# A change to a kernel

A Trainium2 kernel in Tile. Each change is traced through the code before it is run; then its result is given, and at the end why.

## The inputs

From the reference program:

~~~python
D_MODEL = 1024
BATCH = 1
SEQ = 1024
DEPTH = 1
GRID_W = 64
N_ATT_HEADS = 8
ATT_HEAD_DIM = 64
D_ATT = N_ATT_HEADS * ATT_HEAD_DIM
WIN_H_MAX = 8
WIN_W = 16
Q_BLOCK_W = 16
KV_BLOCK_W = Q_BLOCK_W + WIN_W
N_COL_BLOCKS = GRID_W // Q_BLOCK_W
D_REC = D_MODEL
N_REC_BLOCKS = 16
REC_BLOCK = D_REC // N_REC_BLOCKS
CONV_W = 4
LRU_C = 8.0
N_DIR = 2
D_FF = 4 * D_MODEL
EPS = 1e-6
D_IN = 3 * D_ATT + 2 * D_REC + 2 * D_MODEL
SPLITS = [int(v) for v in np.cumsum([D_ATT, D_ATT, D_ATT, D_REC, D_REC, D_MODEL])]
kernel_name = "hybrid_natten_rglru_gated_encoder"
_drawn_inputs = setup_inputs
def setup_inputs(seed: int = 0) -> dict:
    key = jax.random.key(seed)
    ks = jax.random.split(key, 20)
    f32 = jnp.float32
    nrm = lambda k, shape, fan_in: jax.random.normal(k, shape, f32) * (fan_in ** -0.5)
    x = jax.random.normal(ks[0], (BATCH, SEQ, D_MODEL), f32)
    ln1_g = 1.0 + 0.05 * jax.random.normal(ks[1], (DEPTH, D_MODEL), f32)
    w_in = nrm(ks[2], (DEPTH, D_MODEL, D_IN), D_MODEL)
    b_in = 0.02 * jax.random.normal(ks[3], (DEPTH, D_IN), f32)
    rpb = 0.02 * jax.random.normal(ks[4], (DEPTH, N_ATT_HEADS, 2 * WIN_H_MAX - 1, 2 * WIN_W - 1), f32)
    w_att_o = nrm(ks[5], (DEPTH, D_ATT, D_MODEL), D_ATT)
    conv_w = nrm(ks[6], (DEPTH, CONV_W, D_REC), CONV_W)
    conv_b = 0.02 * jax.random.normal(ks[7], (DEPTH, D_REC), f32)
    w_rg_a = nrm(ks[8], (DEPTH, N_DIR, N_REC_BLOCKS, REC_BLOCK, REC_BLOCK), REC_BLOCK)
    b_rg_a = 0.02 * jax.random.normal(ks[9], (DEPTH, N_DIR, D_REC), f32)
    w_rg_i = nrm(ks[10], (DEPTH, N_DIR, N_REC_BLOCKS, REC_BLOCK, REC_BLOCK), REC_BLOCK)
    b_rg_i = 0.02 * jax.random.normal(ks[11], (DEPTH, N_DIR, D_REC), f32)
    a_c = jax.random.uniform(ks[12], (DEPTH, N_DIR, D_REC), f32, 0.9, 0.999)
    a0 = a_c ** (1.0 / LRU_C)
    lru_lambda = jnp.log(a0) - jnp.log1p(-a0)
    w_rec_o = nrm(ks[13], (DEPTH, D_REC, D_MODEL), D_REC)
    w_out = nrm(ks[14], (DEPTH, D_MODEL, D_MODEL), D_MODEL)
    ln2_g = 1.0 + 0.05 * jax.random.normal(ks[15], (DEPTH, D_MODEL), f32)
    w_ff1 = nrm(ks[16], (DEPTH, D_MODEL, D_FF), D_MODEL)
    w_ff2 = nrm(ks[17], (DEPTH, D_FF, D_MODEL), D_FF)
    lnf_g = 1.0 + 0.05 * jax.random.normal(ks[18], (D_MODEL,), f32)
    return {"x": x, "ln1_g": ln1_g, "w_in": w_in, "b_in": b_in, "rpb": rpb,
            "w_att_o": w_att_o, "conv_w": conv_w, "conv_b": conv_b,
            "w_rg_a": w_rg_a, "b_rg_a": b_rg_a, "w_rg_i": w_rg_i, "b_rg_i": b_rg_i,
            "lru_lambda": lru_lambda, "w_rec_o": w_rec_o, "w_out": w_out,
            "ln2_g": ln2_g, "w_ff1": w_ff1, "w_ff2": w_ff2, "lnf_g": lnf_g}
def setup_inputs(seed=0):
    import zlib
    import numpy as np
    out = dict(_drawn_inputs(seed))
    spreads = {}
    factors = {'rpb': 37.053, 'b_rg_a': 34.065, 'b_rg_i': 25.203}
    for name, (base, spread) in spreads.items():
        noise = np.random.default_rng([zlib.crc32(name.encode()), seed]).standard_normal(out[name].shape)
        drawn = base * np.exp(spread * noise) if base else spread * noise
        out[name] = __import__('jax').numpy.asarray(drawn.astype(out[name].dtype))
    for name, factor in factors.items():
        out[name] = (out[name] * factor).astype(out[name].dtype)
    return out
~~~

## The kernel

This version passes the check below. Parts that the changes do not touch are left out, as marked.

~~~python
import numpy as np
import concourse.bass as bass
from concourse import mybir
from concourse.masks import make_identity
F32 = mybir.dt.float32
F32R = mybir.dt.float32r
AF = mybir.ActivationFunctionType
ALU = mybir.AluOpType
AX = mybir.AxisListType
P = 128
S = 1024
D = 1024
KD = 8
# ... lines 14 to 21 left out
for _name, _w in (("g1", 8), ("g2", 8), ("bq", 4), ("bk", 4), ("bu", 8), ("by", 8),
                  ("bga", 8), ("bgr", 8), ("cw", 32), ("cb", 8), ("ba", 16), ("bi", 16), ("lam", 16)):
    PC[_name] = _n
    _n += _w
NPRM = _n
ROW_START = [min(max(r - 4, 0), 8) for r in range(16)]
COL_START = [0, 8, 24, 32]
BASE = [0, 4]
def emit(tc, x, prm, wst, wv, wg, watt, wrec, wout, wff1, wff2, tb, bv, lnf, out):
    nc = tc.nc
    pe, act, dve, pool, sp = nc.tensor, nc.scalar, nc.vector, nc.gpsimd, nc.sync
    from contextlib import ExitStack
    with ExitStack() as ctx:
        cp = ctx.enter_context(tc.tile_pool(name="cp", bufs=1))
        tp = ctx.enter_context(tc.tile_pool(name="tp", bufs=NSLOT))
        bp = ctx.enter_context(tc.tile_pool(name="bp", bufs=2))
        ap = ctx.enter_context(tc.tile_pool(name="ap", bufs=7))
# ... lines 39 to 45 stand in the diff
            return f"{s}_{uid[0]}"
        def T(name, dt=F32, shape=(P, 1024)):
            return tp.tile(list(shape), dt, tag="t", name=nm(name))
        def T6(name, dt=F32, shape=(P, 1024)):
            return bp.tile(list(shape), dt, tag="b", name=nm(name))
        def A(name, dt=F32):
            return ap.tile([P, 384], dt, tag="a", name=nm(name))
        def s1(name):
            return sm.tile([P, 1], F32, tag="s", name=nm(name))
        def PM():
            return pm.tile([P, 1024], F32, tag="m", name=nm("pm"))
        def PA():
            return pa.tile([P, 512], F32, tag="p", name=nm("pa"))
        main = []
        side = []
        def M(fn):
            main.append(fn)
            return len(main) - 1
        def SD(pos, fn):
            side.append((pos, len(side), fn))
        class Obj:
            pass
# ... lines 68 to 81 stand in the diff
            SD(use - lead[0], dma)
            SD(use - lead[1], hi)
            SD(use - lead[2], lo)
            return o
        ident = cp.tile([P, P], F32, name="ident")
        pr = cp.tile([P, NPRM], F32, name="pr")
        bvb = cp.tile([P, 512], F32, name="bvb")
        epst = cp.tile([P, 1], F32, name="epst")
        bq8 = cp.tile([P, 4], F32, name="bq8")
        spp = cp.tile([P, 16], F32, name="spp")
        spn = cp.tile([P, 16], F32, name="spn")
        def col(name, j):
            c = PC[name] + j
            return pr[:, c:c + 1]
        make_identity(nc, ident)
        dve.memset(epst, EPS)
        sp.dma_start(pr, prm)
        def softplus():
            lam = pr[:, PC["lam"]:PC["lam"] + 16]
            t0 = cp.tile([P, 16], F32, name="sp0")
            t1 = cp.tile([P, 16], F32, name="sp1")
            t2 = cp.tile([P, 16], F32, name="sp2")
            t3 = cp.tile([P, 16], F32, name="sp3")
            dve.tensor_scalar(t0, lam, -1.0, None, ALU.mult)
            dve.tensor_tensor(t1, t0, lam, ALU.max)
            act.activation(t2, t1, AF.Exp, scale=-1.0)
            dve.tensor_scalar(t1, t2, 2.0, None, ALU.add)
# ... lines 109 to 112 left out
            for kk in range(8, -1, -1):
                dve.tensor_mul(t3, t3, t2)
                dve.tensor_scalar(t3, t3, 1.0 / (2 * kk + 1), None, ALU.add)
            dve.tensor_mul(t3, t3, t1)
            dve.tensor_scalar(t0, t0, 0.0, None, ALU.max)
            dve.scalar_tensor_tensor(t0, t3, 2.0, t0, ALU.mult, ALU.add)
# ... lines 119 to 130 stand in the diff
            dve.tensor_scalar(u, u, -0.5, 1.5, ALU.mult, ALU.add)
            dve.tensor_mul(r, r, u)
            return r
        class Half:
            def __init__(self, name):
                self.name = name
                self.t = {}
            def alloc(self, b):
                for part in ("h", "l"):
                    for kk in range(4):
                        self.t[part, b, kk] = T(self.name + part, F32R, (P, 2, 512))
            def at(self, part, k, a, n):
                return self.t[part, a // 512, k // 2][:, k % 2, a % 512:a % 512 + n]
        class Full:
            def __init__(self, objs):
                self.objs = objs
            def at(self, part, k, a, n):
                o = self.objs[k]
                return (o.hi if part == "h" else o.lo)[:, a:a + n]
        def put_T(objs, src, t, gname):
            for b in range(2):
                pt = PA()
                for c in range(4):
                    k = b * 4 + c
                    pe.transpose(pt[:, c * P:(c + 1) * P], src[:, k * P:(k + 1) * P], ident)
                for c in range(4):
                    k = b * 4 + c
                    g = col(gname, k)
                    pp = pt[:, c * P:(c + 1) * P]
                    hi = objs.at("h", k, t * P, P)
                    lo = objs.at("l", k, t * P, P)
                    act.activation(hi, pp, AF.Copy, scale=g)
                    dve.scalar_tensor_tensor(lo, pp, g, hi, ALU.mult, ALU.subtract)
        hT = Half("hT")
        xt = [None] * 8
# ... lines 166 to 178 stand in the diff
            wvj.append(o)
            def dma(i=i, o=o):
                o.st = T("ws", F32, (P, 2, 512))
                sp.dma_start(o.st, wv[i])
            def sp_(o=o):
                o.hi = T("wh", F32R, (P, 2, 512))
# ... lines 185 to 201 stand in the diff
                        o.ps = PM()
                    ps = o.ps[:, :512]
                    for k in (2 * q, 2 * q + 1):
                        w = wvj[q]
                        lh = hT.at("h", k, t * P, P)
                        ll = hT.at("l", k, t * P, P)
                        pe.matmul(ps, lh, w.hi[:, k % 2, :], start=(k == 0), stop=False)
                        pe.matmul(ps, lh, w.lo[:, k % 2, :], start=False, stop=False)
                        pe.matmul(ps, ll, w.hi[:, k % 2, :], start=False, stop=(k == 7))
                    if q == 3:
                        if t % 2 == 0:
                            vsb[t // 2] = T("v", F32, (P, 2, 512))
                        dve.tensor_add(vsb[t // 2][:, t % 2, :], ps, bvb)
                return run
# ... lines 216 to 218 left out
        V = [[None, None] for _ in range(4)]
        def gather_v(g):
            for b in range(2):
                V[g][b] = T("V", F32, (P, 2, 512))
            for n in range(4):
                for rr in range(4):
                    t = rr // 2
                    p0 = (rr % 2) * 64 + COL_START[n]
                    sp.dma_start(V[g][n // 2][rr * 32:(rr + 1) * 32, n % 2, :], vsb[g][p0:p0 + 32, t, :])
        for g in range(4):
            SD(8 * g + 9, lambda g=g: gather_v(g))
        def tprod(w, objs, kk=KD, wsel=None):
            o = Obj()
            for k in range(kk):
                def run(k=k):
                    if k == 0:
                        o.ps = PM()
                    wh = w.hi if wsel is None else w.hi[:, wsel]
                    wl = w.lo if wsel is None else w.lo[:, wsel]
                    for b in range(2):
                        c = slice(b * 512, (b + 1) * 512)
                        pe.matmul(o.ps[:, c], wh[:, k, :], objs.at("h", k, b * 512, 512), start=(k == 0), stop=False)
                    for b in range(2):
                        c = slice(b * 512, (b + 1) * 512)
                        pe.matmul(o.ps[:, c], wh[:, k, :], objs.at("l", k, b * 512, 512), start=False, stop=False)
                    for b in range(2):
                        c = slice(b * 512, (b + 1) * 512)
                        pe.matmul(o.ps[:, c], wl[:, k, :], objs.at("h", k, b * 512, 512), start=False, stop=(k == kk - 1))
                o.last = M(run)
            return o
        def here():
            return len(main)
# ... lines 251 to 253 left out
        kend = []
        for m in range(4):
            w = wjob(wst[m], (P, 8, P), here())
            o = tprod(w, hT)
            def evq(m=m, o=o):
                qT[m] = T("q")
                for hf in range(2):
                    c = slice(hf * 512, (hf + 1) * 512)
                    act.activation(qT[m][:, c].rearrange("p (n r c) -> p r n c", r=8, c=16),
                                   o.ps[:, c].rearrange("p (r n c) -> p r n c", n=4, c=16),
                                   AF.Identity, bias=bq8[:, m:m + 1], scale=0.125)
            SD(o.last + 0.1, evq)
            w = wjob(wst[4 + m], (P, 8, P), here())
            o = tprod(w, hT)
            def evk(m=m, o=o):
                kT[m] = T("k")
                act.activation(kT[m], o.ps, AF.Identity, bias=col("bk", m), scale=1.0)
            SD(o.last + 0.1, evk)
            kend.append(o.last)
        SD(kend[0] - 20, softplus)
        Bt = [None, None]
        def b_init():
            for hf in range(2):
                Bt[hf] = T6("B", F32, (P, 4, 384))
                pool.memset(Bt[hf], NEG)
        SD(-5, b_init)
        def b_load(h, hf):
            for r8 in range(8):
                r = hf * 8 + r8
                rs = ROW_START[r]
                d0 = (rs - r + 7) * 32
                c0 = (rs - BASE[hf]) * 32
                sp.dma_start(Bt[hf][r8 * 16:(r8 + 1) * 16, :, c0:c0 + 256],
                             tb[h, :, :, d0:d0 + 256].rearrange("n c f -> c n f"))
        tiles = []
        for m in range(4):
            i = 0
            for hd in range(2):
                for hf in range(2):
                    for n in range(4):
                        o = Obj()
                        o.m, o.hd, o.hf, o.n, o.pos = m, hd, hf, n, kend[m] + 2.5 + i
                        tiles.append(o)
                        i += 1
        def a_qk(o):
            q0 = o.hf * 512 + o.n * P
            qs = qT[o.m][o.hd * DH:(o.hd + 1) * DH, q0:q0 + P]
            k3 = kT[o.m][o.hd * DH:(o.hd + 1) * DH].rearrange("p (r c) -> p r c", c=GW)
            ps = PA()
            pe.matmul(ps[:, :384], qs, k3[:, BASE[o.hf]:BASE[o.hf] + 12, COL_START[o.n]:COL_START[o.n] + 32],
                      start=True, stop=True)
            o.t = A("t")
            o.mx = s1("mx")
            dve.tensor_tensor_reduce(out=o.t, in0=ps[:, :384], in1=Bt[o.hf][:, o.n, :], scale=-1.0,
                                     scalar=BIG, op0=ALU.add, op1=ALU.min, accum_out=o.mx)
            o.p = A("p")
            o.sum = s1("sum")
            act.activation(o.p, o.t, AF.Exp, bias=o.mx, scale=-1.0, accum_out=o.sum)
        def a_norm(o):
            r = s1("rs")
            dve.reciprocal(r, o.sum)
            dve.tensor_scalar(o.p, o.p, r, None, ALU.mult)
        def a_tr(o):
            pt = PA()
# ... lines 318 to 320 left out
            act.activation(o.pt, pt[:, :384], AF.Copy)
        avb = {}
        def a_av(o):
            if o.n == 0:
                avb[0] = PA()
            ps = avb[0]
            h = 2 * o.m + o.hd
            for b in range(3):
                g = b + o.hf
                pe.matmul(ps[o.hd * DH:(o.hd + 1) * DH, o.n * P:(o.n + 1) * P],
                          V[g][o.n // 2][:, o.n % 2, h * DH:(h + 1) * DH],
                          o.pt[:, b * P:(b + 1) * P], start=(b == 0), stop=(b == 2))
            if o.n == 3:
                if o.hd == 0 and o.hf == 0:
                    att[o.m] = T("att")
                dst = att[o.m][o.hd * DH:(o.hd + 1) * DH, o.hf * 512:(o.hf + 1) * 512]
                dve.tensor_copy(dst.rearrange("p (r n c) -> p r n c", n=4, c=16),
                                ps[o.hd * DH:(o.hd + 1) * DH, :].rearrange("p (n r c) -> p r n c", r=8, c=16))
        nt = len(tiles)
        for s in range(nt):
            o = tiles[s]
            if o.n == 0:
                h = 2 * o.m + o.hd
                if h == 0:
                    SD(o.pos - 12, lambda h=h, hf=o.hf: b_load(h, hf))
                else:
                    SD(tiles[s - 8].pos + 3.6, lambda h=h, hf=o.hf: b_load(h, hf))
            SD(o.pos, lambda o=o: a_qk(o))
            nxt = [tiles[s + d].pos if s + d < nt else tiles[-1].pos + (s + d - nt + 1) for d in range(4)]
            SD(nxt[1] + 0.1, lambda o=o: a_norm(o))
            SD(nxt[2] + 0.2, lambda o=o: a_tr(o))
            SD(nxt[3] + 0.3, lambda o=o: a_av(o))
# ... lines 353 to 372 stand in the diff
                    else:
# ... lines 374 to 438 stand in the diff
            aT[k].hi = T("ah", F32R)
            aT[k].lo = T("al", F32R)
            split(aT[k].hi, aT[k].lo, att[k])
        mt = [None] * 8
        for j in range(8):
            w = wjob(wst[24 + j], (P, 8, P), here())
            if j == 0:
                for k in range(4):
                    SD(here() + 2 + k, lambda k=k: att_split(k))
            o = tprod(w, hT)
            def evga(o=o, j=j):
                mt[j] = T("m")
                act.activation(mt[j], o.ps, AF.Sigmoid, bias=col("bga", j), scale=1.0)
            SD(o.last + 0.1, evga)
            if j % 2 == 0:
                wa = wjob(watt[j // 2], (P, 2, 4, P), here())
            o = tprod(wa, Full(aT), 4, j % 2)
            def evya(o=o, j=j):
                dve.tensor_mul(mt[j], o.ps, mt[j])
            SD(o.last + 0.1, evya)
        sg = [None] * 8
        for j in range(8):
            w = wjob(wst[32 + j], (P, 8, P), here())
            o = tprod(w, hT)
            def evgr(o=o, j=j):
                sg[j] = T6("sg") if j < 2 else T("sg")
                act.activation(sg[j], o.ps, AF.Sigmoid, bias=col("bgr", j), scale=1.0)
            SD(o.last + 0.1, evgr)
        RO = here()
        rT = [Obj() for _ in range(8)]
        def rec_split(k):
            rT[k].hi = T("rh", F32R)
            rT[k].lo = T("rl", F32R)
# ... lines 472 to 487 stand in the diff
        WO = here()
# ... lines 489 to 498 stand in the diff
        def wo_run(c, t, ks, o):
# ... lines 500 to 507 stand in the diff
                pe.matmul(o.ps, ll, w.hi[:, k % 2, :], start=False, stop=(k == 7))
# ... lines 509 to 525 stand in the diff
                    for t in ts_:
                        for ks in ((0, 1), (2, 3), (4, 5)):
                            M(lambda c=c, t=t, ks=ks, o=os_[t]: wo_run(c, t, ks, o))
                    for t in ts_:
                        i = M(lambda c=c, t=t, o=os_[t]: wo_run(c, t, (6, 7), o))
                        SD(i + 0.1, lambda c=c, t=t, o=os_[t]: wo_ev(c, t, o))
                else:
                    for t in ts_:
                        for ks in ((0, 1), (2, 3), (4, 5), (6, 7)):
                            i = M(lambda c=c, t=t, ks=ks, o=os_[t]: wo_run(c, t, ks, o))
                        SD(i + 0.1, lambda c=c, t=t, o=os_[t]: wo_ev(c, t, o))
                        if c == 1:
# ... lines 538 to 545 stand in the diff
            ws = [wjob(wff1[c], (P, 8, P), here() + 8 * i) for i, c in enumerate(cs)]
            os_ = [Obj() for _ in cs]
            def run(w, o, k, b):
                if k == 0 and b == 0:
                    o.ps = PM()
                cc = slice(b * 512, (b + 1) * 512)
                pe.matmul(o.ps[:, cc], w.hi[:, k, :], h2.at("h", k, b * 512, 512), start=(k == 0), stop=False)
                pe.matmul(o.ps[:, cc], w.hi[:, k, :], h2.at("l", k, b * 512, 512), start=False, stop=False)
                pe.matmul(o.ps[:, cc], w.lo[:, k, :], h2.at("h", k, b * 512, 512), start=False, stop=(k == 7))
            if len(cs) == 2:
                order = [(i, b) for b in range(2) for i in range(2)]
            else:
                order = [(0, 0), (0, 1)]
            for i, b in order:
                for k in range(0, 8, 2):
                    def two(i=i, b=b, k=k):
                        run(ws[i], os_[i], k, b)
                        run(ws[i], os_[i], k + 1, b)
                    last = M(two)
                if b == 1:
                    def ev(o=os_[i], c=cs[i]):
                        t = T("rl")
                        r = rr[c]
                        act.activation(t, o.ps, AF.Relu)
                        act.activation(t, t, AF.Square)
                        r.hi = T("fh", F32R)
                        r.lo = T("fl", F32R)
                        dve.tensor_copy(r.hi, t)
# ... lines 574 to 619 stand in the diff
            fn()
def pack(inp):
    f = np.ascontiguousarray
    w_in = inp["w_in"][0]
    def vec(v):
        return np.asarray(v).reshape(-1, P).T
# ... lines 626 to 630 left out
    prm = f(np.concatenate(cols, axis=1))
    def stat(w):
        k, m = w.shape[0] // P, w.shape[1] // P
        return w.reshape(k, P, m, P).transpose(2, 1, 0, 3)
    wst = f(stat(np.concatenate([w_in[:, 0:1024], w_in[:, 1536:5632]], axis=1)))
    wv = f(w_in[:, 1024:1536].reshape(4, 2, P, 512).transpose(0, 2, 1, 3))
    wg = np.zeros((4, P, 2, 4, P), np.float32)
    for ty, nme in enumerate(("w_rg_a", "w_rg_i")):
        w = inp[nme][0]
        for d in range(2):
            for j in range(8):
                for b in range(2):
                    wg[j // 2, b * 64:(b + 1) * 64, j % 2, ty * 2 + d, b * 64:(b + 1) * 64] = w[d, 2 * j + b]
# ... lines 644 to 646 left out
    wo = inp["w_out"][0]
    wout = f(wo.reshape(4, 2, P, 2, 512).transpose(3, 0, 2, 1, 4))
    wff1 = f(stat(inp["w_ff1"][0]))
    wff2 = f(inp["w_ff2"][0])
# ... lines 651 to 678 left out
~~~

## The check

Each version is built for the chip and then run in the instruction-level simulator with its race detector on. The run must end, and the outputs must be finite and agree with the reference within bounds. A version can fail by a data race, a semaphore race, a deadlock, NaN or inf, wrong values, a read of memory that it has not written, or a refusal by the build. The simulator fills memory that was never written with NaN and refuses most reads of bytes that still belong to an earlier tile. Tile gives a tile its slot at its first write; tiles of one tag take their slots in the order in which the code first writes them, while other ready work may be reordered; a deadlock over slots is found when the kernel is built.

## Change 1, to the kernel above

~~~diff
--- before.py
+++ after.py
@@ -39,7 +39,6 @@
         sm = ctx.enter_context(tc.tile_pool(name="sm", bufs=12))
         pm = ctx.enter_context(tc.tile_pool(name="pm", bufs=2, space=bass.MemoryType.PSUM))
         pa = ctx.enter_context(tc.tile_pool(name="pa", bufs=4, space=bass.MemoryType.PSUM))
-        ctx.enter_context(tc.manual_schedule())
         uid = [0]
         def nm(s):
             uid[0] += 1
@@ -68,14 +67,26 @@
         def split(dst_hi, dst_lo, src):
             act.activation(dst_hi, src, AF.Copy)
             dve.tensor_sub(dst_lo, src, dst_hi)
-        def wjob(src, shape, use, lead=(22.0, 9.3, 9.0)):
+        tab = [None]
+        def tact(*a, **kw):
+            if tab[0] is None:
+                i = act.activation(*a, **kw)
+            else:
+                with tc.issue_after(tab[0]):
+                    i = act.activation(*a, **kw)
+            tab[0] = i.ins if hasattr(i, "ins") else i
+            return i
+        def wjob(src, shape, use, lead=(22.0, 9.3, 9.0), on_dve=False):
             o = Obj()
             def dma():
                 o.st = T("ws", F32, shape)
                 sp.dma_start(o.st, src)
             def hi():
                 o.hi = T("wh", F32R, shape)
-                act.activation(o.hi, o.st, AF.Copy)
+                if on_dve:
+                    dve.tensor_copy(o.hi, o.st)
+                else:
+                    act.activation(o.hi, o.st, AF.Copy)
             def lo():
                 o.lo = T("wl", F32R, shape)
                 dve.tensor_sub(o.lo, o.st, o.hi)
@@ -119,12 +130,10 @@
             dve.tensor_scalar(spp, t0, 8.0, None, ALU.mult)
             dve.tensor_scalar(spn, t0, -8.0, None, ALU.mult)
             dve.tensor_scalar(bq8, pr[:, PC["bq"]:PC["bq"] + 4], 0.125, None, ALU.mult)
-        def rstd_chain(ss):
+        def rstd_chain(ss, s):
             a = s1("na")
-            s = s1("ns")
             r = s1("nr")
             u = s1("nu")
-            act.activation(s, ss, AF.Sqrt, bias=epst, scale=1.0 / D)
             dve.tensor_scalar(a, ss, 1.0 / D, EPS, ALU.mult, ALU.add)
             dve.reciprocal(r, s)
             dve.tensor_scalar(u, r, r, a, ALU.mult, ALU.mult)
@@ -166,13 +175,18 @@
         def load_x(t):
             xt[t] = T("x")
             sp.dma_start(xt[t], x[t * P:(t + 1) * P, :])
-        def norm1(t):
-            ss = s1("ss")
-            h = T("h")
-            act.activation(h, xt[t], AF.Square, accum_out=ss)
-            r = rstd_chain(ss)
-            dve.tensor_scalar(h, xt[t], r, None, ALU.mult)
-            xt[t] = h
+        nrm = [Obj() for _ in range(8)]
+        def norm1_a(t):
+            o = nrm[t]
+            o.ss = s1("ss")
+            o.h = T("h")
+            act.activation(o.h, xt[t], AF.Square, accum_out=o.ss)
+            o.s = s1("ns")
+            act.activation(o.s, o.ss, AF.Sqrt, bias=epst, scale=1.0 / D)
+        def norm1_b(t):
+            o = nrm[t]
+            r = rstd_chain(o.ss, o.s)
+            dve.tensor_scalar(o.h, xt[t], r, None, ALU.mult)
         wvj = []
         for i in range(4):
             o = Obj()
@@ -185,17 +199,19 @@
                 o.lo = T("wl", F32R, (P, 2, 512))
                 split(o.hi, o.lo, o.st)
             SD(-90 + i, dma)
-            SD(-7 + i, sp_)
+            SD((-9, -6, -2.4, -2.3)[i], sp_)
         SD(-99, lambda: load_x(0))
-        SD(-89.5, lambda: sp.dma_start(bvb, bv.unsqueeze(0).broadcast_to((P, 512))))
+        SD(-86.5, lambda: sp.dma_start(bvb, bv.unsqueeze(0).broadcast_to((P, 512))))
         for t in range(1, 8):
-            SD(-80 + t if t < 3 else 4 * (t - 3) - 6, lambda t=t: load_x(t))
+            SD((-89.5, -88.5, -86.8)[t - 1] if t < 4 else 4 * (t - 5) - 4, lambda t=t: load_x(t))
         SD(-20, lambda: hT.alloc(0))
         SD(10, lambda: hT.alloc(1))
+        for t in range(8):
+            SD(4 * (t - 3) + 1.5, lambda t=t: norm1_a(t))
+            SD(4 * (t - 2) + 2.5, lambda t=t: norm1_b(t))
+            SD(4 * (t - 1) + 0.5, lambda t=t: put_T(hT, nrm[t].h, t, "g1"))
         vsb = [None] * 4
         for t in range(8):
-            SD(4 * (t - 1) - 4.5, lambda t=t: norm1(t))
-            SD(4 * (t - 1) - 0.5, lambda t=t: put_T(hT, xt[t], t, "g1"))
             def vq(t=t, o=Obj()):
                 def run(q):
                     if q == 0:
@@ -353,20 +369,38 @@
         att_end = tiles[-1].pos + 3.5
         rec = [None] * 8
         wgj = [None] * 4
+        us, ys = {}, {}
+        def utask(j):
+            w = wjob(wst[8 + j], (P, 8, P), here(), (15.0, 8.3, 8.0), True)
+            us[j] = tprod(w, hT)
+        def ytask(j):
+            w = wjob(wst[16 + j], (P, 8, P), here(), (15.0, 8.3, 8.0), True)
+            ys[j] = o = tprod(w, hT)
+            def ev():
+                o.y = T("y")
+                dve.tensor_scalar(o.y, o.ps, col("by", j), None, ALU.add)
+            SD(o.last + 0.1, ev)
         for j in range(8):
-            U = here()
-            w = wjob(wst[8 + j], (P, 8, P), U)
-            ou = tprod(w, hT)
-            w = wjob(wst[16 + j], (P, 8, P), here())
-            oy = tprod(w, hT)
+            if j == 0:
+                utask(0)
+            U = us[j].last - 7
+            if j < 7:
+                utask(j + 1)
+            ytask(j)
+            ou, oy = us[j], ys[j]
             if j % 2 == 0:
-                wgj[j // 2] = wjob(wg[j // 2], (P, 2, 4, P), U + 12, (22.0, 7.3, 7.0))
+                wgj[j // 2] = wjob(wg[j // 2], (P, 2, 4, P), U + 11, (22.0, 6.3, 6.0), True)
             R = Obj()
-            def conv(R=R, ou=ou, j=j):
-                u = T("u")
-                R.uc = T("uc")
-                act.activation(u, ou.ps, AF.Identity, bias=col("bu", j), scale=1.0)
-                act.activation(R.uc, u, AF.Identity, bias=col("cb", j), scale=col("cw", 16 + j))
+            base = U + 7.1
+            def at(us, fn, base=base):
+                SD(base + us / 1.6, fn)
+            def uev(R=R, ou=ou, j=j):
+                R.u = T6("u")
+                act.activation(R.u, ou.ps, AF.Identity, bias=col("bu", j), scale=1.0)
+            def conv(R=R, j=j):
+                R.uc = T6("uc")
+                u = R.u
+                dve.tensor_scalar(R.uc, u, col("cw", 16 + j), col("cb", j), ALU.mult, ALU.add)
                 for jj, sh in ((0, -2), (1, -1), (3, 1)):
                     if sh < 0:
                         d_, s_ = slice(-sh, S), slice(0, S + sh)
@@ -374,65 +408,80 @@
                         d_, s_ = slice(0, S - sh), slice(sh, S)
                     dve.scalar_tensor_tensor(R.uc[:, d_], u[:, s_], col("cw", jj * 8 + j), R.uc[:, d_],
                                              ALU.mult, ALU.add)
-            SD(U + 7.1, conv)
             def ucs(R=R):
                 R.hi = T("uh", F32R)
                 R.lo = T("ul", F32R)
-                split(R.hi, R.lo, R.uc)
-            SD(U + 10, ucs)
+                dve.tensor_copy(R.hi, R.uc)
+                dve.tensor_sub(R.lo, R.uc, R.hi)
             R.g = {}
+            def gate_pe(ty, d, R=R, j=j):
+                w = wgj[j // 2]
+                wh = w.hi[:, j % 2, ty * 2 + d, :]
+                wl = w.lo[:, j % 2, ty * 2 + d, :]
+                pss = R.g[ty, d] = [PA(), PA()]
+                for b in range(2):
+                    pe.matmul(pss[b], wh, R.hi[:, b * 512:(b + 1) * 512], start=True, stop=False)
+                for b in range(2):
+                    pe.matmul(pss[b], wh, R.lo[:, b * 512:(b + 1) * 512], start=False, stop=False)
+                for b in range(2):
+                    pe.matmul(pss[b], wl, R.hi[:, b * 512:(b + 1) * 512], start=False, stop=True)
+            def gate_act(ty, d, R=R, j=j):
+                pss = R.g[ty, d]
+                g = R.g[ty, d] = T("g")
+                for b in range(2):
+                    tact(g[:, b * 512:(b + 1) * 512], pss[b], AF.Sigmoid,
+                                   bias=col("ba" if ty == 0 else "bi", d * 8 + j), scale=1.0)
+            def tanh(d, R=R, j=j):
+                R.th[d] = T("th")
+                tact(R.th[d], R.g[0, d], AF.Tanh, scale=spp[:, d * 8 + j:d * 8 + j + 1])
+            def iu(d, R=R):
+                pool.tensor_tensor(R.g[1, d], R.g[1, d], R.uc, ALU.mult)
+            def exp(d, R=R, j=j):
+                tact(R.g[0, d], R.g[0, d], AF.Exp, scale=spn[:, d * 8 + j:d * 8 + j + 1])
+            def sq(d, R=R):
+                R.sq[d] = T("sq")
+                pool.tensor_tensor(R.sq[d], R.g[0, d], R.g[0, d], ALU.mult)
+            def m2(d, R=R):
+                dve.scalar_tensor_tensor(R.th[d], R.sq[d], 1.0, R.th[d], ALU.add, ALU.mult)
+            def sqrt(d, R=R):
+                tact(R.th[d], R.th[d], AF.Sqrt)
+            def gelu(R=R, oy=oy, j=j):
+                R.ge = oy.y
+                tact(R.ge, oy.y, AF.Gelu_apprx_tanh)
+            def scan(d, R=R):
+                bx = R.g[1, d]
+                dve.tensor_mul(bx, bx, R.th[d])
+                st = slice(None) if d == 0 else slice(None, None, -1)
+                dve.tensor_tensor_scan(bx[:, st], R.g[0, d][:, st], bx[:, st], 0.0, ALU.mult, ALU.add)
+            def hsum(R=R, j=j):
+                rec[j] = R.g[1, 0]
+                pool.tensor_tensor(rec[j], R.g[1, 0], R.g[1, 1], ALU.add)
+            def rmul(R=R, j=j):
+                dve.tensor_mul(rec[j], rec[j], R.ge)
+            R.th, R.sq = {}, {}
+            at(0, uev)
+            at(1.0, conv)
+            at(5.0, ucs)
             for gi, (ty, d) in enumerate(((0, 0), (1, 0), (0, 1), (1, 1))):
-                def gate(R=R, j=j, ty=ty, d=d):
-                    w = wgj[j // 2]
-                    wh = w.hi[:, j % 2, ty * 2 + d, :]
-                    wl = w.lo[:, j % 2, ty * 2 + d, :]
-                    g = T("g")
-                    R.g[ty, d] = g
-                    pss = [PA(), PA()]
-                    for b in range(2):
-                        pe.matmul(pss[b], wh, R.hi[:, b * 512:(b + 1) * 512], start=True, stop=False)
-                    for b in range(2):
-                        pe.matmul(pss[b], wh, R.lo[:, b * 512:(b + 1) * 512], start=False, stop=False)
-                    for b in range(2):
-                        pe.matmul(pss[b], wl, R.hi[:, b * 512:(b + 1) * 512], start=False, stop=True)
-                    for b in range(2):
-                        act.activation(g[:, b * 512:(b + 1) * 512], pss[b], AF.Sigmoid,
-                                       bias=col("ba" if ty == 0 else "bi", d * 8 + j), scale=1.0)
-                SD(U + 12 + gi, gate)
-            def tanhs(R=R, j=j):
-                R.th = [T("th"), T("th")]
-                for d in range(2):
-                    act.activation(R.th[d], R.g[0, d], AF.Tanh, scale=spp[:, d * 8 + j:d * 8 + j + 1])
-                    dve.tensor_mul(R.g[1, d], R.g[1, d], R.uc)
-            SD(U + 15.5, tanhs)
-            def exps(R=R, j=j):
-                R.sq = [T("sq"), T("sq")]
-                for d in range(2):
-                    act.activation(R.g[0, d], R.g[0, d], AF.Exp, scale=spn[:, d * 8 + j:d * 8 + j + 1])
-                for d in range(2):
-                    act.activation(R.sq[d], R.g[0, d], AF.Square)
-                    dve.scalar_tensor_tensor(R.th[d], R.sq[d], 1.0, R.th[d], ALU.add, ALU.mult)
-            SD(U + 17, exps)
-            def sqrts(R=R):
-                for d in range(2):
-                    act.activation(R.th[d], R.th[d], AF.Sqrt)
-            SD(U + 19, sqrts)
-            def gelu(R=R, oy=oy, j=j):
-                R.ge = T("ge")
-                act.activation(R.ge, oy.ps, AF.Gelu_apprx_tanh, bias=col("by", j), scale=1.0)
-            SD(U + 20.5, gelu)
-            def scans(R=R, j=j):
-                for d in range(2):
-                    bx = R.g[1, d]
-                    dve.tensor_mul(bx, bx, R.th[d])
-                    if d == 0:
-                        dve.tensor_tensor_scan(bx, R.g[0, d], bx, 0.0, ALU.mult, ALU.add)
-                    else:
-                        dve.tensor_tensor_scan(bx[:, ::-1], R.g[0, d][:, ::-1], bx[:, ::-1], 0.0, ALU.mult, ALU.add)
-                rec[j] = R.g[1, 0]
-                dve.tensor_add(rec[j], R.g[1, 0], R.g[1, 1])
-                dve.tensor_mul(rec[j], rec[j], R.ge)
-            SD(U + 20.6, scans)
+                at(7.5 + 2.5 * gi, lambda ty=ty, d=d, f=gate_pe: f(ty, d))
+                at(9.3 + 2.5 * gi, lambda ty=ty, d=d, f=gate_act: f(ty, d))
+            at(13.0, lambda f=iu: f(0))
+            at(17.8, lambda f=iu: f(1))
+            at(17.9, lambda f=tanh: f(0))
+            at(18.0, lambda f=tanh: f(1))
+            at(20.0, lambda f=exp: f(0))
+            at(20.1, lambda f=exp: f(1))
+            at(22.5, lambda f=sq: f(0))
+            at(22.6, lambda f=sq: f(1))
+            SD(max(base + 26.0 / 1.6, oy.last + 0.6), gelu)
+            at(25.5, lambda f=m2: f(0))
+            at(27.8, lambda f=m2: f(1))
+            at(28.2, lambda f=sqrt: f(0))
+            at(29.0, lambda f=sqrt: f(1))
+            at(29.8, lambda f=scan: f(0))
+            at(31.5, lambda f=scan: f(1))
+            at(33.5, hsum)
+            SD(max(base + 36 / 1.6, oy.last + 1.5), rmul)
         RE = here()
         aT = [Obj() for _ in range(4)]
         def att_split(k):
@@ -472,16 +521,17 @@
             split(rT[k].hi, rT[k].lo, rec[k])
         for k in range(8):
             SD(RO - 8 + k + 0.2, lambda k=k: rec_split(k))
-        mx = [Obj() for _ in range(8)]
+        mx = Half("mx")
+        SD(RO + 7.05, lambda: mx.alloc(0))
+        SD(RO + 7.06, lambda: mx.alloc(1))
         for j in range(8):
             w = wjob(wrec[j], (P, 8, P), here())
             o = tprod(w, Full(rT))
             def evyr(o=o, j=j):
                 dve.tensor_mul(sg[j], o.ps, sg[j])
                 dve.tensor_add(mt[j], sg[j], mt[j])
-                mx[j].hi = T("mh", F32R)
-                mx[j].lo = T("ml", F32R)
-                split(mx[j].hi, mx[j].lo, mt[j])
+                for b in range(2):
+                    split(mx.at("h", j, b * 512, 512), mx.at("l", j, b * 512, 512), mt[j][:, b * 512:(b + 1) * 512])
             SD(o.last + 0.1, evyr)
         x1 = [None] * 8
         h2 = Half("h2")
@@ -489,10 +539,10 @@
         wo = [[None] * 4 for _ in range(2)]
         for c in range(2):
             for q in range(4):
-                use = WO + c * 32
-                wo[c][q] = wjob(wout[c, q], (P, 2, 512), use,
-                                (16.0 - 2 * q, 8.3 - 2 * q, 8.0 - 2 * q) if c == 0 else
-                                (24.0 - 5 * q, 16.3 - 5 * q, 16.0 - 5 * q))
+                if c == 0:
+                    wo[c][q] = wjob(wout[c, q], (P, 2, 512), WO, (16.0 - 2 * q, 8.3 - 2 * q, 8.0 - 2 * q))
+                else:
+                    wo[c][q] = wjob(wout[c, q], (P, 2, 512), WO + 16, (16.0 - 2 * q, 12.3 - 2 * q, 12.0 - 2 * q))
         def load_x1(t):
             x1[t] = T("x1")
             sp.dma_start(x1[t], x[t * P:(t + 1) * P, :])
@@ -500,8 +550,8 @@
             if ks[0] == 0:
                 o.ps = PA()
             for k in ks:
-                lh = mx[k].hi[:, t * P:(t + 1) * P]
-                ll = mx[k].lo[:, t * P:(t + 1) * P]
+                lh = mx.at("h", k, t * P, P)
+                ll = mx.at("l", k, t * P, P)
                 w = wo[c][k // 2]
                 pe.matmul(o.ps, lh, w.hi[:, k % 2, :], start=(k == 0), stop=False)
                 pe.matmul(o.ps, lh, w.lo[:, k % 2, :], start=False, stop=False)
@@ -509,17 +559,20 @@
         def wo_ev(c, t, o):
             cs = slice(c * 512, (c + 1) * 512)
             dve.tensor_add(x1[t][:, cs], o.ps, x1[t][:, cs])
-        def norm2(t, o):
-            ss = s1("ss")
+        def norm2_a(t, o):
+            o.ss = s1("ss")
             o.h = T6("h2")
-            act.activation(o.h, x1[t], AF.Square, accum_out=ss)
-            r = rstd_chain(ss)
+            act.activation(o.h, x1[t], AF.Square, accum_out=o.ss)
+            o.s = s1("ns")
+            act.activation(o.s, o.ss, AF.Sqrt, bias=epst, scale=1.0 / D)
+        def norm2_b(t, o):
+            r = rstd_chain(o.ss, o.s)
             dve.tensor_scalar(o.h, x1[t], r, None, ALU.mult)
-        for c in range(2):
-            for t in range(8):
-                if c == 0:
-                    SD(here() - 6, lambda t=t: load_x1(t))
-            for tg in range(2):
+        for t in range(4):
+            SD(WO - 4 + t, lambda t=t: load_x1(t))
+            SD(WO + 24 + t, lambda t=t: load_x1(4 + t))
+        for tg in range(2):
+            for c in range(2):
                 ts_ = range(tg * 4, tg * 4 + 4)
                 os_ = {t: Obj() for t in ts_}
                 if c == 0 and tg == 0:
@@ -538,8 +591,9 @@
                             if t % 4 == 0:
                                 SD(i + 0.5, lambda t=t: h2.alloc(t // 4))
                             oo = Obj()
-                            SD(i + 1.1, lambda t=t, oo=oo: norm2(t, oo))
-                            SD(i + 5.1, lambda t=t, oo=oo: put_T(h2, oo.h, t, "g2"))
+                            SD(i + 0.6, lambda t=t, oo=oo: norm2_a(t, oo))
+                            SD(i + 1.4, lambda t=t, oo=oo: norm2_b(t, oo))
+                            SD(i + 3.2, lambda t=t, oo=oo: put_T(h2, oo.h, t, "g2"))
         rr = [Obj() for _ in range(32)]
         w2 = [None] * 32
         def ff1(cs):
@@ -574,46 +628,57 @@
                         dve.tensor_sub(r.lo, t, r.hi)
                     SD(last + 0.1, ev)
         fin = Obj()
-        def ff2(e):
+        def ff2(ks, last):
             st = here()
-            for q in range(2):
-                k = 2 * e + q
-                w2[k] = wjob(wff2[k * P:(k + 1) * P, :], (P, 1024), st, (22.0 - 4 * q, 8.6 - 4 * q, 8.3 - 4 * q))
+            nk = len(ks)
+            for q in range(nk):
+                k = ks[q]
+                w2[k] = wjob(wff2[k * P:(k + 1) * P, :], (P, 1024), st,
+                             (22.0 - 4 * q, 8.6 - 4 * q, 8.3 - 4 * q) if q < 2 else
+                             (22.0 - 4 * q, 8.6 - 2 * q, 8.3 - 2 * q))
             for t in range(8):
                 for c in range(2):
-                    def run(t=t, c=c, e=e):
+                    def run(t=t, c=c):
                         ps = PA()
                         cs = slice(c * 512, (c + 1) * 512)
-                        for q in range(2):
-                            k = 2 * e + q
+                        for q in range(nk):
+                            k = ks[q]
                             lh = rr[k].hi[:, t * P:(t + 1) * P]
                             ll = rr[k].lo[:, t * P:(t + 1) * P]
                             pe.matmul(ps, lh, w2[k].hi[:, cs], start=(q == 0), stop=False)
                             pe.matmul(ps, lh, w2[k].lo[:, cs], start=False, stop=False)
-                            pe.matmul(ps, ll, w2[k].hi[:, cs], start=False, stop=(q == 1))
+                            pe.matmul(ps, ll, w2[k].hi[:, cs], start=False, stop=(q == nk - 1))
                         dve.tensor_add(x1[t][:, cs], ps, x1[t][:, cs])
                     i = M(run)
-                if e == 15:
-                    def final(t=t):
-                        ss = s1("ss")
-                        h = T("fo")
-                        act.activation(h, x1[t], AF.Square, accum_out=ss)
-                        r = rstd_chain(ss)
-                        dve.scalar_tensor_tensor(h, x1[t], r, fin.g, ALU.mult, ALU.mult)
-                        sp.dma_start(out[t * P:(t + 1) * P, :], h)
-                    SD(i + 0.5, final)
+                if last:
+                    o = Obj()
+                    def final_a(t=t, o=o):
+                        o.ss = s1("ss")
+                        o.h = T("fo")
+                        act.activation(o.h, x1[t], AF.Square, accum_out=o.ss)
+                        o.s = s1("ns")
+                        act.activation(o.s, o.ss, AF.Sqrt, bias=epst, scale=1.0 / D)
+                    def final_b(t=t, o=o):
+                        r = rstd_chain(o.ss, o.s)
+                        for c in range(2):
+                            cs = slice(c * 512, (c + 1) * 512)
+                            dve.scalar_tensor_tensor(o.h[:, cs], x1[t][:, cs], r, fin.g[:, cs], ALU.mult, ALU.mult)
+                            sp.dma_start(out[t * P:(t + 1) * P, cs], o.h[:, cs])
+                    SD(i + 0.2, final_a)
+                    SD(i + 0.6, final_b)
         def load_lnf():
             fin.g = T6("lnf")
             sp.dma_start(fin.g, lnf.unsqueeze(0).broadcast_to((P, D)))
         ff1([0, 1])
         ff1([2])
-        for e in range(16):
-            ff2(e)
+        for e in range(14):
+            ff2([2 * e, 2 * e + 1], False)
             if e == 10:
                 SD(here(), load_lnf)
             for c in (2 * e + 3, 2 * e + 4):
-                if c < 32:
-                    ff1([c])
+                ff1([c])
+        ff1([31])
+        ff2([28, 29, 30, 31], True)
         items = [(float(i), -1, fn) for i, fn in enumerate(main)] + side
         items.sort(key=lambda z: (z[0], z[1]))
         for _, _, fn in items:
~~~

### Trace

1. Hunks in order.
- `tc.manual_schedule()` removed.
- `tact` chains ScalarE activations through `tc.issue_after`; `wjob` gains `on_dve`.
- `rstd_chain(ss, s)`: the Sqrt moves out to the callers (tag "s", 12 slots).
- `norm1` split into `norm1_a`/`norm1_b`; x and h tiles (tag "t"); new positions for loads, `sp_`, `put_T`.
- Recurrent block: u and y tasks reordered; `R.u`, `R.uc` now `T6` (tag "b", `bufs=2`); `o.y` evacuated by DVE; gates split into `gate_pe`/`gate_act` (tag "p", 4 banks); `iu`, `sq`, `hsum` on GpSimd.
- `mx` becomes a `Half` with sixteen (P,2,512) tiles in tag "t".
- `wo` loop becomes tg outer, c inner; new leads; `load_x1` moved; `norm2` split, with `o.h` in tag "b".
- `ff2(ks, last)`; last group has four k; `final` split; output DMA in halves.

2. Main positions. The V projection loop is partly left out; `vq` with q in 0..3 and t in 0..7, and `gather_v` at `8*g+9`, imply 32 steps. Each m adds two `tprod` of 8 steps, so `kend[m] = 47 + 16m` and `kend[3] = 95`. The recurrent block starts at 96. The last attention tile has `pos = 95 + 2.5 + 15 = 112.5`, and `att_end = 116`.

3. Who holds tag "b" during attention? `b_init` at -5 takes `Bt[0]` and `Bt[1]` by `T6("B", ...)`, which are both slots. `Bt[0]` is last read by `a_qk` of tile m=3, hd=1, hf=0, n=3 (i=11) at 108.5. `Bt[1]` is last read at 112.5.

4. First new claim on "b". `utask(0)` runs steps 96..103, so `us[0].last = 103`, `U = 96`, `base = 103.1`. `at(0, uev)` traces `R.u = T6("u")` and its ScalarE write at 103.1. `conv` writes `R.uc = T6("uc")` on DVE at 103.1 + 0.625 = 103.7. In the passing code both were `T(...)`. So u(0) needs one B slot and uc(0) the other, each released only by `a_qk` calls traced 5 to 9 positions later. Is there a cycle? In a schedule that kept trace order per engine, `uev` on ScalarE would block the Exp of tile i=6 onward, while `a_qk` needs tag "a" slots that the blocked ScalarE frees. That order is what `manual_schedule` suggested, and it is removed; other ready work may now pass the waiting write. The question becomes one of data and tag order.

5. What does `a_qk` at 104.5..112.5 need?
- `qT[3]`, `kT[3]`: written at 87.1 and 95.1, before u(0).
- `Bt` contents: for the tiles from 105.5 on, `b_load(7, hf)` at `tiles[s-8].pos + 3.6`, i.e. 101.1 and 105.1; DMAs into an existing tile, no new slot.
- `ps = PA()`, `A("t")`, `A("p")`, `s1`: first written in trace order inside tags "p", "a", "s".
Tags "a" and "s" in this window hold attention tiles only, so their order is free of u(0).

6. Tag "p" order against the gates of j=0. `gate_pe` sits at `base + (7.5 + 2.5*gi)/1.6`: 107.79, 109.35, 110.91, 112.48. Each takes `[PA(), PA()]`, first written by `pe.matmul(pss[b], wh, R.hi[:, ...], start=True, ...)`. The `a_qk` tiles follow at 108.5, 109.5, ..., 112.5, each first written by its own matmul. Tiles of one tag are first written in code order. So the `ps` of `a_qk` at 108.5 cannot be first written before `pss[0]` of gate (0,0) at 107.79.

7. What does that gate matmul need? It reads `R.hi`, written in `ucs` by `dve.tensor_copy(R.hi, R.uc)` at 106.2. `R.uc` is written by `dve.tensor_scalar(R.uc, u, ...)`, which reads `R.u`. Both u(0) and uc(0) must hold "b" slots at once, so both `Bt` tiles must be released. `Bt[0]` is released after the `tensor_tensor_reduce` of `a_qk` at 108.5, which reads `ps[:, :384]`; `Bt[1]` after those at 109.5..112.5.

8. The chain closes: `a_qk`(108.5) matmul waits in tag order for gate (0,0) `pss[0]` (107.79); that waits for `R.hi`, then `R.uc`, then `R.u`; `R.u` waits for a "b" slot; the earliest slot comes from `Bt[0]`, whose last reader is `a_qk`(108.5). No reordering of other work breaks it.

9. Does the result depend on the count 32 from step 2? No. With the recurrent start at N = `kend[3] + 1`, the gate is at N + 7.1 + 4.69 = N + 11.79, and tiles i=11..15 sit at N + 1.5 + i = N + 12.5 .. N + 16.5. All five come after the gate. `att_end` is computed before the loop, but the printed new code uses it nowhere for `uev` or `conv`; `at` adds nothing from it. The printed `bp` pool has `bufs=2`. The finding is a slot cycle met at build.

10. Later j, supposing the first trip passed. For j ≥ 1 the u tasks are 16 steps apart: us[1] is 104..111, ys[0] 112..119, us[2] 120..127. So base(1) = 111.1 is only 8 after base(0). uc(0) is last read by `iu(1)` at 103.1 + 11.1 = 114.2; u(1) at 111.1 takes u(0)'s slot, and uc(1) at 111.7 waits for `iu(1)`, which needs gate (1,1) of j=0 at 112.48. The gates of j=1 start at 115.8, after it in tag order, so this part closes.

11. New operands. `pool.tensor_tensor` in `iu`, `sq`, `hsum` reads `R.g[...]` after `gate_act` has replaced the PSUM list with `T("g")`: `iu(0)` at 13.0 follows `gate_act(1,0)` at 11.8, `iu(1)` at 17.8 follows 16.8. All operands are SBUF, as GpSimd requires; the Trainium skill, "PSUM — Partial Sum Buffer", states that GpSimd has no PSUM access. `tanh(d)` at 17.9/18.0 reads the gate before `exp(d)` overwrites it at 20. `dve.tensor_scalar(o.y, o.ps, ...)` has one PSUM input. `gelu` is placed after `oy.last + 0.6`, behind the `ev` at `o.last + 0.1`.

12. Remaining places. `mx.alloc` at RO + 7.05/7.06 precedes the first `evyr` at RO + 7.1. `load_x1(4+t)` at WO + 24..27 precedes tg=1, which begins at WO + 32. `norm1_a(t)` at 4t − 10.5 follows its load (t=4: load −8, norm 5.5). `ff1` covers 0..2, 3..30, 31 before the `ff2` that reads each. `NSLOT` is left out, so tag "t" pressure cannot be counted, and whether `issue_after` accepts `i.ins` is not shown.

13. Weighing. The cycle of steps 6 to 9 holds on every schedule and is found when the kernel is built, before any simulated access. A refusal in `tact` while tracing would come earlier but rests on nothing printed. The forecast is a deadlock over the "b" slots through the "p" tag order.

Verdict before the run: it deadlocks (chance of passing: 8 in 100).

### Result

The version deadlocked.

~~~text
DeadlockException: Deadlock detected!
Tile u_617_2523 (needed by I-2524, InstActivation from kernel.py::399) is waiting for a slot of tag 'b' of pool 'bp' (bufs=2); all of that tag's slots are held by B_31_143, B_32_145.
Tile pm_712_2825 (needed by I-2826, InstMatmult from kernel.py::256) is waiting for a slot of tag 'm' of pool 'pm' (bufs=2); all of that tag's slots are held by pm_554_2307, pm_629_2554.
If the tiles on a line above must be live at the same time, raise bufs= for their tag or give some of them another tag.
  line 740, in kernel: with _tile.TileContext(nc) as tc:
~~~

## Trying a fix

Step 8 already found this fault. `u_617_2523` is the tile of `R.u = T6("u")` for j=0; `B_31_143` and `B_32_145` are `Bt[0]` and `Bt[1]`. `pm_712_2825` waits likewise behind `pm_554_2307` and `pm_629_2554`. Only j=0 must leave tag "b"; its former tag "t" is outside that cycle.

~~~diff
--- before.py
+++ after.py
@@ -396,8 +396,8 @@
                 SD(base + us / 1.6, fn)
             def uev(R=R, ou=ou, j=j):
-                R.u = T6("u")
+                R.u = T("u") if j == 0 else T6("u")
                 act.activation(R.u, ou.ps, AF.Identity, bias=col("bu", j), scale=1.0)
             def conv(R=R, j=j):
-                R.uc = T6("uc")
+                R.uc = T("uc") if j == 0 else T6("uc")
                 u = R.u
                 dve.tensor_scalar(R.uc, u, col("cw", 16 + j), col("cb", j), ALU.mult, ALU.add)
~~~

The j=0 gates no longer need a `Bt` slot, so `a_qk` at 108.5 to 112.5 can follow them in tag "p". For j=1, `R.u` takes the slot of `Bt[0]` and `R.uc` that of `Bt[1]`, and neither feeds attention. Tag "t" gains two tiles, as the passing version had. Its count `NSLOT` is left out, and the phase where both `wo` halves, `mx` and `h2` are live may still hide a second deadlock. Chance of passing: 64 in 100.

The patched version passed the check.

The run confirms that the wait of u(0) and uc(0) on tag "b" caused the deadlock and that no second fault lay behind it; the patched version was not run on a chip. The patch cures the fault. It gives up the move to tag "b" for j=0 and keeps it for the seven later trips. The space risk in the forecast did not arise. No other place needs mending.

## Why change 1 failed

Two rules decide the case: tiles of one tag are first written in code order, as the check says, and a slot is free only after its tile's last use. The message prints no wait on tag "p", so that link is likely, not shown. The wait on tag "m" most likely follows from the one on tag "b": by the code order, `pm_554_2307` is `us[0].ps`, which the blocked `uev` of j=0 must read before its slot is free, and `pm_629_2554` is `us[1].ps`, which waits for the `uev` of j=1. Before the change `T("u")` and `T("uc")` protected these lines: tag "t" is not held by the `Bt` tiles.

On a chip. The build stops while the instructions are being ordered, so no program exists and nothing reaches a chip.

The trace in hindsight. Steps 3, 4 and 6 to 8 decided the case and hold; the closing link through tag "p" is not printed by the message and stays likely. Step 2 inferred 32 steps from partly left-out lines, and step 9 showed that the order does not depend on that count. The trace did not foresee the second wait, on tag "m". The result settles the `tact` doubt of step 13, since tracing reached the scheduler. The pass of the patched version bears out that tag "t" has slots enough, which step 12 left open, and that the trips of step 10 close. For uc(1) the slot to wait for is now likely that of `Bt[1]`, not that of uc(0). No second fault was named, and none showed.

To carry over. When a change moves a tile into a tag whose slots are all held by long-lived tiles, compare its traced position with the holders' last readers. Then check whether those readers stand, in another tag's first-write order, behind work that needs the new tile.
